# A change to a kernel

A Trainium2 kernel in raw Bass. Each change is traced through the code before it is run; then its result is given, and at the end why.

## The inputs

From the reference program:

~~~python
D_MODEL = 1024
BATCH = 1
SEQ = 512
DEPTH = 2
DEC_BATCH = 8
DEC_SEQ = 8
PAST_LEN = 256
PAGE_SIZE = 128
N_HEADS = 4
HEAD_K = 128
HEAD_V = 128
MIX_W = N_HEADS * HEAD_V
N_BRANCH = 4
CHUNK = 64
CONV_W = 4
GDN_CONV_CH = 3 * MIX_W
DIFF_DK = 64
Q_BLOCK = 128
N_KEYS = 128
N_EXPERTS = N_KEYS * N_KEYS
PEER_HEADS = 8
PEER_DK = 128
PEER_TOPK = 16
PEER_BLOCK = 256
EPS = 1e-6
SPLIT_SIZES = (MIX_W, MIX_W, MIX_W, MIX_W,
               MIX_W, MIX_W, MIX_W, MIX_W,
               GDN_CONV_CH, MIX_W, N_HEADS, N_HEADS,
               N_HEADS * 2 * DIFF_DK, N_HEADS * 2 * DIFF_DK, MIX_W,
               N_BRANCH * D_MODEL)
N_IN = sum(SPLIT_SIZES)
kernel_name = 'hybrid_retention_hgrn2_gdn_diffattn_peer_step'
~~~

The reference program's inputs, by name, type and shape:

~~~text
x_prompt: float32 [1, 512, 1024]
x_sample: float32 [8, 8, 1024]
state_ret: float32 [2, 8, 4, 128, 128]
state_hgrn: float32 [2, 8, 4, 128, 128]
state_gdn: float32 [2, 8, 4, 128, 128]
state_gdn_conv: float32 [2, 8, 3, 1536]
cache_k: float32 [2, 20, 128, 4, 2, 64]
cache_v: float32 [2, 20, 128, 4, 128]
page_table: int32 [8, 2]
norm_mix: float32 [2, 1024]
w_in: float32 [2, 1024, 11784]
ret_norm: float32 [2, 512]
hgrn_lb_logits: float32 [2, 512]
hgrn_norm: float32 [2, 512]
gdn_conv: float32 [2, 4, 1536]
gdn_a_log: float32 [2, 4]
gdn_dt_bias: float32 [2, 4]
gdn_norm: float32 [2, 512]
diff_q_norm: float32 [2, 64]
diff_k_norm: float32 [2, 64]
diff_lambda: float32 [2, 4, 64]
diff_norm: float32 [2, 512]
w_branch: float32 [2, 4, 512, 1024]
w_out: float32 [2, 1024, 1024]
norm_ffn: float32 [2, 1024]
peer_wq: float32 [2, 1024, 2048]
peer_keys: float32 [2, 8, 2, 128, 128]
peer_u: float32 [2, 16384, 1024]
peer_v: float32 [2, 16384, 1024]
~~~

## The kernel

This version passes the check below. Parts that the changes do not touch are left out, as marked.

~~~python
from contextlib import ExitStack, contextmanager
import numpy as np
import concourse.bass as bass
from concourse import mybir
F32 = mybir.dt.float32
F32R = mybir.dt.float32r
F16 = mybir.dt.float16
U32 = mybir.dt.uint32
I32 = mybir.dt.int32
ALU = mybir.AluOpType
ACT = mybir.ActivationFunctionType
AX_X = mybir.AxisListType.X
P = 128
# ... lines 14 to 16 left out
SEQ = 512
DEC_B, DEC_T = 8, 8
NS = DEC_B * DEC_T
N = SEQ + NS
TILES = 5
NP_ = TILES * P
HALF = N // 2
# ... lines 24 to 30 left out
DK = 64
EPS = 1e-6
K_SCALE = float(P) ** -0.5
S_SCALE = float(DK) ** -0.5
PH_HEADS = 8
TOPK = 16
NKEY = 128
FAR = 1e30
BANK = 512
G_SCALE = 4096.0
# ... lines 41 to 66 left out
L_NM, L_NF = 0, KD
# ... lines 68 to 87 left out
    def link(instruction):
        count[0] += 1
        instruction.then_inc(sem, 1)
        engine.wait_ge(sem, count[0])
    return link
def bank(T, b, width=BANK):
    return T.ps[:, b * BANK:b * BANK + width]
# ... lines 95 to 110 left out
def pe_ahead(nc, pe, T, s, slots, u, b, banks=1):
# ... lines 112 to 118 left out
        last = nc.tensor.matmul(bank(T, b)[:, 0:HALF], T.wr[:, slot, k, :], T.xn[:, k, a * HALF:(a + 1) * HALF],
                                start=(k == 0), stop=(k == KD - 1))
    last.then_inc(s["ahead"], 1)
def load_tile(sp, T, s, l, h, column, slot, after=0):
# ... lines 123 to 125 left out
def act_take(nc, act, T, s, u, b, dst, func=ACT.Copy, scale=1.0, dst_minus=None):
    cols = slice(u % 2 * HALF, (u % 2 + 1) * HALF)
# ... lines 128 to 130 left out
    nc.scalar.activation(dst[:, cols], bank(T, b)[:, 0:HALF], func, scale=scale).then_inc(s["taken"], 1)
def pe_value_tile(nc, T, t, b):
    for k in range(KD):
        last = nc.tensor.matmul(bank(T, b)[:, 0:2 * P], tile(T.xn[:, k, :], t), T.wtm[:, k, :],
                                start=(k == 0), stop=(k == KD - 1))
# ... lines 136 to 139 left out
def norm_stage(nc, T, l, first):
# ... lines 141 to 143 left out
    with stage(nc, *names) as (block, s):
# ... lines 145 to 154 left out
        def _(act):
# ... lines 156 to 159 left out
            act.wait_ge(s["summed"], 1)
            nc.scalar.activation(T.rs, halves(T, 0), ACT.Ln, bias=T.eps, scale=1.0 / D).then_inc(s["scaled"], 1)
            act.wait_ge(s["scaled"], 1)
            nc.scalar.activation(T.rs, T.rs, ACT.Exp, scale=-0.5).then_inc(s["rooted"], 1)
            if not first:
                for k in range(KD):
                    act.wait_ge(s["normed"], k + 1)
                    nc.scalar.copy(T.xh[:, k, :], T.xn[:, k, 0:N]).then_inc(s["high"], 1)
            if first:
# ... lines 169 to 174 left out
                nc.scalar.activation(T.ga2, T.ga2, ACT.Exp, scale=-1.0).then_inc(s["sp_exp"], 1)
# ... lines 176 to 182 left out
        def _(pe):
# ... lines 184 to 186 left out
            wide_product(nc, T, 0, lambda k: T.ones, lambda k: T.sq[:, k, :], KD).then_inc(s["summed"], 1)
# ... lines 188 to 198 left out
        def _(dve):
# ... lines 200 to 204 left out
            g0 = L_NM if first else L_NF
# ... lines 206 to 216 left out
            if first:
                lp = T.pl[:, L_LAM:L_LAM + 4 * DK].rearrange("p (a b d) -> p a b d", a=2, b=2)
                link(nc.vector.tensor_tensor(T.lprod, lp[:, :, 0, :], lp[:, :, 1, :], ALU.mult))
                nc.vector.tensor_reduce(T.lam[:, 0:2], T.lprod, AX_X, ALU.add).then_inc(s["lam_ready"], 1)
# ... lines 221 to 228 left out
                nc.vector.tensor_tensor(T.ga, ab[:, :, 0:H],
                                        T.pl[:, L_DT:L_DT + H].unsqueeze(1).to_broadcast([P, TILES, H]),
                                        ALU.add).then_inc(s["a_ready"], 1)
                dve.wait_ge(s["sp_exp"], 1)
                nc.vector.tensor_scalar(T.ga2, T.ga2, 1.0, None, ALU.add).then_inc(s["sp_in"], 1)
# ... lines 234 to 240 left out
def first_head_stage(nc, T, l):
    with stage(nc, *W_SEMS, *AHEAD, "hc_in", "values_in", "valued", "copied") as (block, s):
# ... lines 243 to 263 left out
        def _(act):
            for u in range(6):
                act_take(nc, act, T, s, u, u % 2, T.ret[u // 2], ACT.Silu if u >= 4 else ACT.Copy)
            for t in range(TILES):
                act.wait_ge(s["valued"], t + 1)
                nc.scalar.copy(T.vt[:, t, 0:2 * P], bank(T, 2 + t)[:, 0:2 * P]).then_inc(s["copied"], 1)
# ... lines 270 to 272 left out
        last = nc.tensor.matmul(T.ps[:, t * P:(t + 1) * P], T.kt[:, t, :], values(t), start=True, stop=True)
# ... lines 274 to 278 left out
        last = nc.tensor.matmul(bank(T, 2 + a), T.kt[0:NS, 4, :],
                                T.vx[0:NS, 4 * a:4 * a + 4, :], start=True, stop=True)
    last.then_inc(s["u_sample"], 1)
def pe_outputs(nc, pe, T, s, values, q_prompt, q_sample):
    for t in range(4):
        o = T.ps[:, 4 * BANK + t * P:4 * BANK + (t + 1) * P]
        nc.tensor.matmul(o, values(t), tile(T.sc, t), start=True, stop=(t == 0))
        if t:
            nc.tensor.matmul(o, T.st[:, t, :], tile(q_prompt, t), start=False, stop=True)
    nc.tensor.matmul(bank(T, 5, P), values(4), tile(T.sc, 4), start=True, stop=False)
    for b in range(DEC_B):
        last = nc.tensor.matmul(bank(T, 5)[:, b * DEC_T:(b + 1) * DEC_T], T.s_in[:, b, :],
                                q_sample[:, SEQ + b * DEC_T:SEQ + (b + 1) * DEC_T],
                                start=False, stop=(b == DEC_B - 1))
    last.then_inc(s["o_ready"], 1)
def dve_spread_values(nc, T, s, values):
    nc.vector.tensor_tensor(T.vx[0:NS], values.unsqueeze(1).to_broadcast([NS, DEC_B, P]),
                            T.general[0:NS, C_BS:C_BS + DEC_B].unsqueeze(2).to_broadcast([NS, DEC_B, P]),
                            ALU.mult).then_inc(s["vx_ready"], 1)
def dve_prompt_states(nc, dve, T, s, link, decay):
    dve.wait_ge(s["u_prompt"], 1)
    link(nc.vector.tensor_copy(T.st[:, 1, :], T.ps[:, 0:P]))
    for t in range(1, 4):
        op = nc.vector.scalar_tensor_tensor(out=T.st[:, t + 1, :], in0=T.st[:, t, :], scalar=decay[:, t:t + 1],
                                            in1=T.ps[:, t * P:(t + 1) * P], op0=ALU.mult, op1=ALU.add)
# ... lines 304 to 306 left out
def dve_sample_states(nc, dve, T, s, link, decay):
    dve.wait_ge(s["s_loaded"], 16)
    link(nc.vector.tensor_tensor(T.s_new[:], T.s_in[:], decay.unsqueeze(2).to_broadcast([P, DEC_B, P]), ALU.mult))
    dve.wait_ge(s["u_sample"], 1)
    nc.vector.tensor_tensor(T.s_new[:], T.s_new[:],
                            T.ps[:, 2 * BANK:4 * BANK].rearrange("p (s v) -> p s v", s=DEC_B),
                            ALU.add).then_inc(s["s_ready"], 1)
# ... lines 314 to 322 left out
def act_root(nc, act, T, s):
    act.wait_ge(s["o_summed"], 1)
    nc.scalar.activation(T.rs, halves(T, 6), ACT.Ln, bias=T.eps, scale=1.0 / P).then_inc(s["o_mean"], 1)
    act.wait_ge(s["o_mean"], 1)
    nc.scalar.activation(T.rs, T.rs, ACT.Exp, scale=-0.5).then_inc(s["o_root"], 1)
# ... lines 328 to 333 left out
    link(nc.vector.scalar_tensor_tensor(out=two(out), in0=two(bank(T, 4, N)), scalar=gain, in1=T.rs,
                                        op0=ALU.mult, op1=ALU.mult))
# ... lines 336 to 341 left out
def retention_stage(nc, T, l, h, slot):
# ... lines 343 to 345 left out
    with stage(nc, *W_SEMS, *AHEAD, "small_in", "scored", "turned", "sc_ready", *FINISH, *STATES) as (block, s):
# ... lines 347 to 375 left out
        def _(act):
            def take(u):
                b = 1 if u < 3 else 1 - u % 2
                if u < 2:
                    act_take(nc, act, T, s, u, b, hq, scale=K_SCALE)
# ... lines 381 to 392 left out
        def _(dve):
# ... lines 394 to 396 left out
            nc.vector.tensor_tensor(T.kt[:], bank(T, 6, NP_).rearrange("p (t k) -> p t k", t=TILES),
                                    T.hc[:, H_KD:H_KD + TILES].unsqueeze(2).to_broadcast([P, TILES, P]),
# ... lines 399 to 407 left out
def act_take_gdn(nc, act, T, s, u, b):
# ... lines 409 to 414 left out
    if a == 0:
        nc.scalar.copy(xp[:, 3:3 + HALF], bank(T, b)[:, 0:HALF]).then_inc(s["taken"], 1)
    else:
        nc.scalar.copy(xp[:, 3 + HALF:3 + SEQ], bank(T, b)[:, 0:SEQ - HALF])
        nc.scalar.copy(history(xp)[:, :, 3:3 + DEC_T],
                       bank(T, b)[:, SEQ - HALF:HALF].rearrange("p (s t) -> p s t", s=DEC_B)).then_inc(s["taken"], 1)
def hgrn_stage(nc, T, l, h, slot):
# ... lines 422 to 427 left out
    with stage(nc, *W_SEMS, *AHEAD, "lb_in", "lb_exp", "level_v", "level_a", "scored", "masked_",
# ... lines 429 to 442 left out
        def _(pe):
# ... lines 444 to 447 left out
            for t in range(TILES):
# ... lines 449 to 452 left out
                for i in range(n):
                    lhs, rhs = (ke[0], q) if i == 0 else (ke[i - 1], qf[i - 1])
                    last = nc.tensor.matmul(T.ps[:, b * BANK + i * P:b * BANK + (i + 1) * P],
# ... lines 456 to 472 left out
        def _(act):
# ... lines 474 to 476 left out
            for r in range(LEVELS):
# ... lines 478 to 480 left out
                nc.scalar.copy(blocks(qf[r + 1], r)[:, :, 0, :], blocks(qf[r], r)[:, :, 0, :])
                nc.scalar.copy(blocks(ke[r + 1], r)[:, :, 1, :], blocks(ke[r], r)[:, :, 1, :]).then_inc(s["level_a"], 1)
# ... lines 483 to 491 left out
        def _(dve):
# ... lines 493 to 498 left out
            link(nc.vector.tensor_reduce(lb[:, 2:3], lb[:, 0:2], AX_X, ALU.add))
            link(nc.vector.reciprocal(lb[:, 2:3], lb[:, 2:3]))
            link(nc.vector.tensor_scalar(lb[:, 0:2], lb[:, 0:2], lb[:, 2:3], None, ALU.mult))
            link(nc.vector.tensor_tensor(lb[:, 1:2], lb[:, 0:1], lb[:, 1:2], ALU.add))
            link(nc.vector.tensor_tensor(lb[:, 1:2], lb[:, 1:2], lb[:, 0:1], ALU.subtract))
            link(nc.vector.tensor_tensor(lb[:, 1:2], lb[:, 1:2], T.pl[:, L_LB:L_LB + 1], ALU.mult))
            link(nc.vector.tensor_scalar(lb[:, 3:4], lb[:, 1:2], -1.0, 1.0, ALU.mult, ALU.add))
            link(nc.vector.tensor_scalar(fd, f, lb[:, 3:4], lb[:, 1:2], ALU.mult, ALU.add))
# ... lines 507 to 510 left out
            for r in range(LEVELS):
# ... lines 512 to 517 left out
                wide = lambda c: pair[:, :, c].unsqueeze(2).to_broadcast([P, nb, 1 << r])
# ... lines 519 to 524 left out
                dve.sem_inc(s["level_v"], 1)
# ... lines 526 to 529 left out
            for t in range(TILES):
# ... lines 531 to 533 left out
                nc.vector.tensor_tensor(masked[:, 0:n * P], T.ps[:, b * BANK:b * BANK + n * P],
                                        T.general[:, C_MSK:C_MSK + n * P], ALU.mult).then_inc(s["masked_"], 1)
                dve.wait_ge(s["masked_"], t + 1)
                link(nc.vector.tensor_reduce(tile(T.sc, t), masked[:, 0:n * P].rearrange("p (m i) -> p i m", m=n),
                                             AX_X, ALU.add))
                dve.sem_inc(s["sc_ready"], 1)
# ... lines 540 to 545 left out
def gdn_stage(nc, T, l, h, slot, more):
# ... lines 547 to 557 left out
    col, ecol, tcol, kcol, becol = (T.cols[:, i * TILES:(i + 1) * TILES] for i in range(5))
    d8 = T.cols[:, 5 * TILES:5 * TILES + DEC_B]
# ... lines 560 to 565 left out
    with stage(nc, *W_SEMS, *AHEAD, *names, *FINISH, *STATES) as (block, s):
# ... lines 567 to 590 left out
        def _(pe):
# ... lines 592 to 599 left out
            one = lambda c: bank(T, 6)[:, c:c + 1]
            for t in range(TILES):
                nc.tensor.matmul(one(t), ut(t), T.lgh[:, t, :], start=True, stop=True)
                total = T.ones if t < 4 else T.general[:, C_BLK:C_BLK + P]
                nc.tensor.matmul(one(TILES + t), total, T.lgh[:, t, :], start=True, stop=True)
# ... lines 605 to 691 left out
        def _(act):
            def take(u):
                if u < 4:
                    act_take(nc, act, T, s, u, 3 if u == 1 else 7, T.att[u // 2])
                else:
                    act_take(nc, act, T, s, u, 7 if u < 10 else u - 10, T.ret[u // 2 - 3],
                             ACT.Silu if u >= 10 else ACT.Copy)
            take(0)
            take(1)
            for c, dst in enumerate((q, k, v)):
                act.wait_ge(s["conv_done"], c + 1)
                nc.scalar.activation(dst[:, 0:N], dst[:, 0:N], ACT.Silu).then_inc(s["silu_done"], 1)
# ... lines 704 to 706 left out
            for c, src in enumerate((q, k)):
                nc.scalar.activation(sq[c][:, 0:N], src[:, 0:N], ACT.Square).then_inc(s["sq_done"], 1)
# ... lines 709 to 711 left out
            for c in range(2):
                act.wait_ge(s["ss_ln"], c + 1)
                nc.scalar.activation(sq[c][:, 0:N], sq[c][:, 0:N], ACT.Exp, scale=-0.5).then_inc(s["ss_root"], 1)
            act.wait_ge(s["ahead"], 5)
            nc.scalar.copy(T.vt[:, 0:4, 2 * P:3 * P], bank(T, 7).rearrange("p (t v) -> p t v", t=4)
# ... lines 717 to 727 left out
            nc.scalar.copy(rt, bank(T, 4, NP_)).then_inc(s["rt_ready"], 1)
            for r in range(1, LEVELS):
                n = TILES if r < 3 else 4
                act.wait_ge(s["w_done"], r)
                nc.scalar.copy(wz[:, 0:n * P], bank(T, 0, n * P)).then_inc(s["w_out"], 1)
                if r == 1:
                    act.wait_ge(s["ahead"], 6)
                    nc.scalar.copy(T.vt[:, 4, 2 * P:3 * P], bank(T, 7, P)).then_inc(s["taken"], 1)
# ... lines 736 to 740 left out
            nc.scalar.copy(kss[:, 0:NS], bank(T, 4)[:, 0:NS]).then_inc(s["kss_copied"], 1)
            for t in range(TILES):
                act.wait_ge(s["delta_done"], t + 1)
                nc.scalar.copy(tile(delta, t), bank(T, 1, P)).then_inc(s["delta_ready"], 1)
# ... lines 745 to 753 left out
        def _(dve):
            link = chained(dve, s["chain_v"])
            wide = lambda ap: ap.unsqueeze(2).to_broadcast([P, TILES, P])
            link(nc.vector.tensor_copy(T.lgh, T.logg[:, :, bass.ds(h, 1)]))
            link(nc.vector.tensor_copy(T.bth, T.beta[:, :, bass.ds(h, 1)]))
# ... lines 759 to 763 left out
            for c, dst in enumerate((q, k, v)):
                tap = lambda j: T.ph[:, Q_CONV + 4 * c + j:Q_CONV + 4 * c + j + 1]
                ds = dst[:, SEQ:N].rearrange("p (s t) -> p s t", s=DEC_B)
                nc.vector.tensor_scalar(dst[:, 0:SEQ], xp[c][:, 0:SEQ], tap(0), None, ALU.mult)
                link(nc.vector.tensor_scalar(ds, hist(c)[:, :, 0:DEC_T], tap(0), None, ALU.mult))
                for j in range(1, 4):
                    nc.vector.scalar_tensor_tensor(out=dst[:, 0:SEQ], in0=xp[c][:, j:j + SEQ], scalar=tap(j),
                                                   in1=dst[:, 0:SEQ], op0=ALU.mult, op1=ALU.add)
                    link(nc.vector.scalar_tensor_tensor(out=ds, in0=hist(c)[:, :, j:j + DEC_T], scalar=tap(j),
                                                        in1=ds, op0=ALU.mult, op1=ALU.add))
                dve.sem_inc(s["conv_done"], 1)
            for c, dst in enumerate((q, k)):
                dve.wait_ge(s["ss_root"], c + 1)
                nc.vector.scalar_tensor_tensor(out=dst[:, 0:N], in0=dst[:, 0:N], scalar=K_SCALE if c == 0 else 1.0,
# ... lines 778 to 783 left out
            dve.sem_inc(s["cols_done"], 1)
            link(nc.vector.tensor_tensor(kcol, tcol, col, ALU.subtract))
            dve.sem_inc(s["small_done"], 1)
# ... lines 787 to 800 left out
            dve.sem_inc(s["sc_ready"], 1)
            spread = lambda i, n=TILES: mask(i).unsqueeze(1).to_broadcast([P, n, P])
            link(nc.vector.tensor_tensor(tiled(rr), tiled(bmat), spread(1), ALU.mult))
            link(nc.vector.scalar_tensor_tensor(out=tiled(rr), in0=tiled(rr), scalar=-1.0, in1=spread(0),
                                                op0=ALU.mult, op1=ALU.add))
            dve.sem_inc(s["r1_ready"], 1)
# ... lines 807 to 813 left out
            for r in range(1, LEVELS):
# ... lines 815 to 820 left out
                dve.sem_inc(s["rt_ready"], 1)
                if r == LEVELS - 1:
                    dve.sem_inc(s["level_done"], 1)
# ... lines 824 to 827 left out
            for t in range(4):
                if t == 0:
                    nc.vector.tensor_copy(tile(xr, 0), tile(bv, 0)).then_inc(s["x_ready"], 1)
                else:
                    dve.wait_ge(s["ks_done"], t)
                    nc.vector.scalar_tensor_tensor(out=tile(xr, t), in0=bank(T, 0, P), scalar=becol[:, t:t + 1],
                                                   in1=tile(bv, t), op0=ALU.mult, op1=ALU.add).then_inc(s["x_ready"], 1)
# ... lines 835 to 837 left out
                else:
                    nc.vector.scalar_tensor_tensor(out=T.st[:, t + 1, :], in0=T.st[:, t, :], scalar=tcol[:, t:t + 1],
                                                   in1=bank(T, 6, P), op0=ALU.mult, op1=ALU.add).then_inc(s["st_step"], 1)
                dve.wait_ge(s["st_step"], t + 1)
            dve.sem_inc(s["st_ready"], 1)
            dve.wait_ge(s["kss_turned"], 1)
            nc.vector.scalar_tensor_tensor(out=tile(xr, 4), in0=bank(T, 5, P), scalar=becol[:, 4:5],
                                           in1=tile(bv, 4), op0=ALU.mult, op1=ALU.add).then_inc(s["x_ready"], 1)
# ... lines 846 to 849 left out
def attention_stage(nc, T, l, h, slot, more):
# ... lines 851 to 860 left out
    mx, sm = T.cols[:, 0:2], T.cols[:, 2:4]
# ... lines 862 to 867 left out
    with stage(nc, *names, *FINISH) as (block, s):
        s["w"] = [None, None, s["w2"], s["w3"]]
        @block.sync
        def _(sp):
# ... lines 872 to 880 left out
            with sp.Fori(0, DEC_B * PAGES) as i:
                page = sp.value_load(T.pt[0:1, bass.ds(i, 1)], min_val=0, max_val=N_PHYS - 1)
                sp.dma_start(kc[:, bass.ds(i * PAGE, PAGE)], T.d["cache_k"][l, page, h]).then_inc(s["kv_in"], 16)
                sp.dma_start(vc[:, bass.ds(i * PAGE, PAGE)], T.d["cache_v"][l, page, h]).then_inc(s["kv_in"], 16)
# ... lines 885 to 893 left out
        def _(pe):
# ... lines 895 to 907 left out
            def scores(t, c):
                if t:
                    pe.wait_ge(s["biased"], 2 * (t - 1) + c + 1)
                rows = slice(c * DK, (c + 1) * DK)
                nc.tensor.matmul(bank(T, c)[:, 0:(t + 1) * P], tile(q, t)[rows], k[rows, 0:(t + 1) * P],
# ... lines 913 to 960 left out
        def _(act):
            def copy_values(t):
                act.wait_ge(s["valued"], t + 1)
                nc.scalar.copy(T.vt[:, t, 0:2 * P], bank(T, 3)[:, 0:2 * P]).then_inc(s["copied"], 1)
            for c, src in enumerate((q, k)):
                nc.scalar.activation(sq[c][:, 0:N], src[:, 0:N], ACT.Square).then_inc(s["sq_done"], 1)
            if more:
                copy_values(0)
            for c in range(2):
                act.wait_ge(s["ss_done"], c + 1)
                nc.scalar.activation(two(sq[c]), halves(T, 4 + 2 * c), ACT.Ln, bias=T.eps, scale=1.0 / DK
                                     ).then_inc(s["ss_ln"], 1)
            for c in range(2):
                act.wait_ge(s["ss_ln"], c + 1)
                nc.scalar.activation(sq[c][:, 0:N], sq[c][:, 0:N], ACT.Exp, scale=-0.5).then_inc(s["ss_root"], 1)
            if more:
                copy_values(1)
            for i, (t, c) in enumerate(rounds):
# ... lines 979 to 981 left out
                nc.scalar.activation(prob[c][:, 0:(t + 1) * P], score[c][:, 0:(t + 1) * P], ACT.Exp,
                                     bias=mx[:, c:c + 1], scale=S_SCALE, accum_out=sm[:, c:c + 1]).then_inc(s["exped"], 1)
                if c == 1:
# ... lines 985 to 987 left out
                    nc.scalar.copy(at[:, 0:(t + 1) * P], bank(T, 2)[:, 0:(t + 1) * P]).then_inc(s["at_ready"], 1)
# ... lines 989 to 991 left out
            nc.scalar.activation(prob[0][:, 0:PAST + NS], score[0][:, 0:PAST + NS], ACT.Exp, bias=mx[:, 0:1],
                                 scale=S_SCALE, accum_out=sm[:, 0:1]).then_inc(s["exped"], 1)
# ... lines 994 to 997 left out
            nc.scalar.copy(at[:, 0:PAGES * NS], bank(T, 2)[:, 0:PAGES * NS]).then_inc(s["s_at"], 1)
            nc.scalar.copy(at[0:NS, PAGES * NS:(PAGES + 1) * NS],
# ... lines 1000 to 1003 left out
        def _(dve):
            link = chained(dve, s["chain_v"])
            for c, dst in enumerate((q, k)):
                dve.wait_ge(s["ss_root"], c + 1)
                nc.vector.scalar_tensor_tensor(out=dst[:, 0:N], in0=dst[:, 0:N],
# ... lines 1009 to 1012 left out
            def softmax_input(i, c, dist, src, n):
                if i >= 2:
                    dve.wait_ge(s["exped"], min(i, 8) - 1 if i < 8 else 8)
                nc.vector.scalar_tensor_tensor(out=score[c][:, 0:n], in0=dist, scalar=slope, in1=src,
                                               op0=ALU.mult, op1=ALU.add).then_inc(s["biased"], 1)
# ... lines 1018 to 1036 left out
            nc.vector.tensor_tensor(qm.rearrange("p (a t) -> p a t", t=NS),
                                    q[:, SEQ:N].unsqueeze(1).to_broadcast([P, 2 * (DEC_B + 1), NS]),
# ... lines 1039 to 1048 left out
            link(nc.vector.tensor_tensor(T.cols[:, 4:5], T.ph[:, Q_DN:Q_DN + 1], T.pl[:, L_OL:L_OL + 1], ALU.mult))
            dve_finish(nc, dve, T, s, link, T.cols[:, 4:5], slot, None)
# ... lines 1051 to 1055 left out
def merge_stage(nc, T, l):
    with stage(nc, "w_even", "w_odd", "w_free", "gated", "sig_done", "added", "chain_v") as (block, s):
        w_in = (s["w_even"], s["w_odd"])
# ... lines 1059 to 1065 left out
        def _(pe):
            pe.sem_inc(s["w_free"], 2)
# ... lines 1068 to 1085 left out
        def _(dve):
            dve.sem_inc(s["added"], 2)
            with dve.Fori(0, KD) as m:
                for b in range(4):
# ... lines 1090 to 1095 left out
                    else:
# ... lines 1097 to 1100 left out
                        out = T.ma if b < 3 else two(T.mt[:, bass.ds(m, 1), :].rearrange("p a n -> p (a n)"))
                        nc.vector.tensor_tensor(out, T.ma, T.sg[i], ALU.add).then_inc(s["added"], 1)
def out_stage(nc, T, l):
    with stage(nc, "w_even", "w_odd", "x_in", "produced", "added", "x_out") as (block, s):
        w_in = (s["w_even"], s["w_odd"])
# ... lines 1106 to 1116 left out
        def _(pe):
            pe.sem_inc(s["produced"], 2)
# ... lines 1119 to 1125 left out
        def _(dve):
            dve.sem_inc(s["added"], 2)
            dve.wait_ge(s["x_in"], 16)
            with dve.Fori(0, KD // 2) as g:
                for i in range(2):
                    dve.wait_ge(s["produced"], 2 * g + i + 3)
                    row = two(T.h[:, bass.ds(2 * g + i, 1), :].rearrange("p a n -> p (a n)"))
                    nc.vector.tensor_tensor(row, row, halves(T, 2 * i), ALU.add).then_inc(s["added"], 1)
# ... lines 1134 to 1137 left out
CH = 32
CHUNKS = N // CH
GT = 8
BEATS = CH // GT
# ... lines 1142 to 1152 left out
def split_product(nc, T, out, slot, a):
    cols = slice(a * HALF, (a + 1) * HALF)
    for k in range(KD):
        for wp, xp in ((T.wh, T.xh), (T.wh, T.xl), (T.wl, T.xh)):
            last = nc.tensor.matmul(out, wp[:, slot, k, :], xp[:, k, cols],
                                    start=(k == 0 and wp is T.wh and xp is T.xh),
                                    stop=(k == KD - 1 and wp is T.wl))
    return last
def lookup_stage(nc, T, l):
    LOW = -3.0e38
    LOOPS = CHUNKS // 2
# ... lines 1164 to 1170 stand in the diff
        w_out = (s["w_even"], s["w_odd"])
        @block.gpsimd
        def _(pool):
            nc.gpsimd.iota(T.iota[:], pattern=[[1, P]], base=0, channel_multiplier=0,
                           allow_small_or_imprecise_dtypes=True).then_inc(s["counted"], 1)
        @block.sync
        def _(sp):
# ... lines 1178 to 1202 left out
            def beats(cc, last):
                for i in range(2):
                    for b in range(BEATS):
                        k = 8 * cc + BEATS * i + b
                        at = BEATS * i + b
# ... lines 1208 to 1212 left out
                                         ).then_inc(raw_in[slot], 16)
                        sp.wait_ge(s["drained"], TILES_STATIC + k + 2)
                        if b:
                            sp.dma_start(T.d["gd"][U_STATIC // 4 + 2 * cc + i, :, b - 1], T.go[:, b - 1]
                                         ).then_inc(g_out[b - 1], 16)
# ... lines 1218 to 1224 stand in the diff
                beats(cc, False)
            beats(LOOPS - 1, True)
            sp.wait_ge(s["drained"], TILES_ALL + 2)
            sp.dma_start(T.d["gd"][HALVES - 1, :, 3], T.go[:, 3]).then_inc(g_out[3], 16)
# ... lines 1229 to 1233 left out
        def _(pe):
            def product(n, par, slot):
                pe.wait_ge(s["low"], n + 1)
                pe.wait_ge(s["drained"], n + 1)
                for a in range(2):
                    last = split_product(nc, T, bank(T, 2 * par + a)[:, 0:HALF], slot, a)
                last.then_inc(s["used"], 1)
            def scores(j):
                pe.wait_ge(s["keys_in"], 16)
                pe.wait_ge(s["drained"], query_tile(j) + 3)
                pe.wait_ge(s["kept"], j + 1)
                for t in range(TILES):
                    last = nc.tensor.matmul(tile(bank(T, 4 + 2 * (j % 2), NP_), t), tile(T.qt[j % 2], t),
                                            T.keys[:, j, :], start=True, stop=True)
# ... lines 1248 to 1261 stand in the diff
                    scores(is_query[n - 1])
            pe.wait_ge(s["found"], 1)
            for z in range(3):
                if z == 2:
# ... lines 1266 to 1269 left out
            def beats(cc):
                for i in range(2):
                    for b in range(BEATS):
                        k = 8 * cc + BEATS * i + b
                        product(TILES_STATIC + k, b % 2, b % WRING)
                        sums(k, b % 2)
            with pe.Fori(0, LOOPS) as cc:
                beats(cc)
        @block.scalar
        def _(act):
# ... lines 1280 to 1286 stand in the diff
                nc.scalar.copy(T.wh[:, slot], T.raw[:, slot]).then_inc(s["high"], 1)
            def keep(j):
                act.wait_ge(s["scored"], j + 1)
                h = j // 2
                if h >= 2:
                    act.wait_ge(s["topped"], h - 1)
                nc.scalar.copy(T.scr[:, h % 2, :, j % 2, :], bank(T, 4 + 2 * (j % 2), NP_).rearrange(
                    "p (t k) -> p t k", t=TILES)).then_inc(s["kept"], 1)
            act.sem_inc(s["used"], WRING)
            for n in range(LEAD):
                high(n, n // WRING + 1, n % WRING)
            for n in range(TILES_STATIC):
# ... lines 1299 to 1302 left out
                src = halves(T, 2 * (n % 2))
                if n in is_query:
# ... lines 1305 to 1307 left out
                    nc.scalar.copy(two(T.qt[j % 2]), src).then_inc(s["drained"], 1)
                else:
# ... lines 1310 to 1312 left out
                    nc.scalar.activation(two(T.go[:, r % 4]), src, ACT.Gelu).then_inc(s["drained"], 1)
# ... lines 1314 to 1316 left out
            def beats(cc, last):
                for i in range(2):
                    for b in range(BEATS):
                        k = 8 * cc + BEATS * i + b
                        n = TILES_STATIC + k
                        if not last or BEATS * i + b + LEAD < 8:
                            more = (TILES_STATIC + BEATS * i + b + LEAD) // WRING + 1
                            high(n + LEAD, 2 * cc + more, (b + LEAD) % WRING)
                        act.wait_ge(s["used"], n + WRING + 1)
                        act.wait_ge(g_out[b], 16 * (2 * cc) + 16 * (U_STATIC // 4 + i))
# ... lines 1327 to 1338 stand in the diff
                beats(cc, False)
# ... lines 1340 to 1346 stand in the diff
            link = chained(dve, s["chain_v"])
            v = nc.vector
            def low(n, slot):
                dve.wait_ge(s["high"], n + 1)
                nc.vector.tensor_tensor(T.wl[:, slot], T.raw[:, slot], T.wh[:, slot].bitcast(F32),
                                        ALU.subtract).then_inc(s["low"], 1)
            def lows(first, count):
# ... lines 1354 to 1360 stand in the diff
                for r in range(2):
                    part = slice(8 * r, 8 * r + 8)
                    v.memset(T.spare, 0.0)
                    for j in rows:
                        last = v.max(values[:, j, part], scores[:, j, :])
# ... lines 1366 to 1369 left out
                    for j in rows:
# ... lines 1371 to 1374 left out
                    if r == 0:
                        v.memset(T.spare, 0.0)
                        for j in rows:
# ... lines 1378 to 1380 left out
            shape = [P, TILES, TOPK, TOPK]
            flat = lambda ap: ap.rearrange("p t k -> p (t k)")
            iota = T.iota[:, 0:TOPK].unsqueeze(1).to_broadcast([P, TILES * TOPK, TOPK])
            for h in range(PH_HEADS):
# ... lines 1385 to 1389 left out
                dve.sem_inc(s["topped"], 1)
                nc.vector.tensor_copy(T.i1f, T.i1u)
                side = T.t1.rearrange("p (t z) a -> p t z a", z=2)
                link(nc.vector.tensor_tensor(
                    T.cand.rearrange("p t (a b) -> p t a b", a=TOPK), side[:, :, 0, :].unsqueeze(3).to_broadcast(shape),
                    side[:, :, 1, :].unsqueeze(2).to_broadcast(shape), ALU.add))
# ... lines 1396 to 1404 left out
                for z, place in enumerate((T.paf, T.pbf)):
                    link(nc.vector.tensor_tensor(eq, flat(place).unsqueeze(2).to_broadcast([P, TILES * TOPK, TOPK]),
                                                 iota, ALU.is_equal))
                    link(nc.vector.tensor_tensor(eq4, eq4, sidei[:, :, z, :].unsqueeze(2).to_broadcast(shape), ALU.mult))
                    link(nc.vector.tensor_reduce(T.found[:, z, :, h * TOPK:(h + 1) * TOPK], eq4, AX_X, ALU.add))
# ... lines 1410 to 1412 left out
            rows = [P, TILES * PH_HEADS, TOPK]
            link(nc.vector.tensor_copy(T.gs, t2[:, :, 0]))
            nc.vector.tensor_tensor(t2, t2, T.gs.unsqueeze(2).to_broadcast(rows), ALU.subtract
                                    ).then_inc(s["exp_in"], 1)
            dve.wait_ge(s["exped"], 1)
            link(nc.vector.tensor_reduce(T.gs, t2, AX_X, ALU.add))
            link(nc.vector.reciprocal(T.gs, T.gs))
            link(nc.vector.scalar_tensor_tensor(
                out=T.found[:, 2].rearrange("p t (h k) -> p (t h) k", k=TOPK), in0=t2, scalar=G_SCALE,
                in1=T.gs.unsqueeze(2).to_broadcast(rows), op0=ALU.mult, op1=ALU.mult))
            dve.sem_inc(s["found"], 1)
            lows(n, 1)
            for z in range(3):
                dve.wait_ge(s["turned"], z + 1)
                nc.vector.tensor_copy(T.ix[:, z, :], bank(T, 4 + 2 * (z % 2), NP_)).then_inc(s["tail"], 1)
# ... lines 1428 to 1452 stand in the diff
def value_stage(nc, T, l):
    LOOPS = BLOCKS // 2 - 1
    TOTAL = STEPS * BLOCKS
    with stage(nc, "h_in", "h_out", "w0", "w1", "g0", "g1", "v0", "v1", "v2", "v3", "weighed", "a_high", "a_low",
               "v_high", "v_low", "v_used", "evicted") as (block, s):
        w_in = (s["w0"], s["w1"])
        g_in = (s["g0"], s["g1"])
        v_in = (s["v0"], s["v1"], s["v2"], s["v3"])
        @block.sync
        def _(sp):
# ... lines 1463 to 1494 left out
            for g in range(2):
                rows = slice(4 * g, 4 * g + 4)
                sp.wait_ge(s["evicted"], 12 + 6 * (2 * BLOCKS - 2 + g) + 6)
                sp.dma_start(T.d["xs"][rows].rearrange("m p n -> p m n"), T.h[:, rows]).then_inc(s["h_out"], 16)
                sp.dma_start(T.d["y"][rows].rearrange("m p n -> p m n"), T.h[:, rows]).then_inc(s["h_out"], 16)
            sp.wait_ge(s["h_out"], 64)
        @block.tensor
        def _(pe):
            def step(p, b, x):
# ... lines 1504 to 1509 left out
                for m in range(4):
                    if first:
                        pe.wait_ge(s["evicted"], 6 * q + (6, 7, 9, 10)[m])
# ... lines 1513 to 1528 left out
        def _(act):
            act.sem_inc(s["v_used"], 4)
            def v_high(p, x):
# ... lines 1532 to 1534 left out
                nc.scalar.copy(T.vh[:, x % 4], T.vr[:, x % 4]).then_inc(s["v_high"], 1)
            def a_high(p, b, row):
                act.wait_ge(s["weighed"], 2 * p + row // 4 + 1)
                nc.scalar.copy(T.gh[:, b * ROWS + row, :], T.gb[:, row // 4, row % 4, :]).then_inc(s["a_high"], 1)
# ... lines 1539 to 1556 left out
        def _(dve):
            dve.sem_inc(s["evicted"], 12)
            def weigh(p, part):
                dve.wait_ge(w_in[part], 16 * p + 16)
                dve.wait_ge(g_in[part], 16 * p + 16)
                rows = T.gb[:, part].rearrange("p r (c n) -> p r c n", n=CH)
                nc.vector.tensor_tensor(rows, rows, T.wb[:, part].rearrange("p c r n -> p r c n"), ALU.mult
# ... lines 1564 to 1568 left out
                                        ALU.subtract).then_inc(s["a_low"], 1)
            def v_low(p, x):
                dve.wait_ge(s["v_high"], STEPS * p + x + 1)
                nc.vector.tensor_tensor(T.vl[:, x % 4], T.vr[:, x % 4], T.vh[:, x % 4].bitcast(F32),
                                        ALU.subtract).then_inc(s["v_low"], 1)
# ... lines 1574 to 1589 stand in the diff
            for x in range(LEAD):
                v_low(0, x)
            weigh(0, 1)
            for row in range(2, ROWS):
                a_low(0, 0, row)
# ... lines 1595 to 1615 left out
def program(nc, d):
    T = Memory()
    T.d = d
    with ExitStack() as keep:
        def sb(ctx, name, shape, dt=F32, side=None):
            return ctx.enter_context(nc.sbuf_tensor(name, shape, dt, side=side))
        T.ps = keep.enter_context(nc.psum_tensor("ps", [P, 8 * BANK], F32))
        core = sb(keep, "core", [P, 2, P])
        T.ident, T.ones = core[:, 0, :], core[:, 1, :]
        T.eps = sb(keep, "eps", [P, 1])[:]
# ... lines 1626 to 1636 left out
        with nc.Fori(0, DEPTH) as l, ExitStack() as layer:
            with ExitStack() as ctx:
# ... lines 1639 to 1643 left out
                with ExitStack() as sub:
# ... lines 1645 to 1658 left out
                    T.cols = sb(sub, "cols", [P, 40])
# ... lines 1660 to 1667 left out
                    T.lgh = small[:, 96:101].unsqueeze(2)
                    T.bth = small[:, 104:109].unsqueeze(2)
# ... lines 1670 to 1700 left out
                    norm_stage(nc, T, l, False)
            with ExitStack() as ctx:
                T.raw = sb(ctx, "raw", [P, WRING, KD, P])
                T.wh = sb(ctx, "wh", [P, WRING, KD, P], F32R)
                T.wl = sb(ctx, "wl", [P, WRING, KD, P], F32R)
# ... lines 1706 to 1714 stand in the diff
                qt = sb(ctx, "qt", [P, 2, NP_])
                T.qt = [qt[:, i, :] for i in range(2)]
                T.scr = sb(ctx, "scr", [P, 2, TILES, 2, NKEY])
                T.t1 = sb(ctx, "t1", [P, 2 * TILES, TOPK])[:]
                T.i1u = sb(ctx, "i1u", [P, 2 * TILES, TOPK], U32)[:]
# ... lines 1720 to 1732 left out
            with ExitStack() as ctx:
                T.h = sb(ctx, "h3", [P, KD, N])
                T.wb = sb(ctx, "wb", [P, 2, CHUNKS, 4, CH])
# ... lines 1736 to 1742 left out
def br_slot(b, h):
    return bass.ds(4 * b + h, 1)
# ... lines 1745 to 1800 left out
def lay_out(i):
# ... lines 1802 to 1808 left out
    kt = lambda m: m.reshape(m.shape[0], KD, P, -1).transpose(0, 2, 1, 3)
# ... lines 1810 to 1815 left out
    cols = (rq, rk, rg, hq, hf, hg, gq, gk, gv, gg, dq, dk, dv)
    a["w_cm"] = c(np.stack([np.stack([kt(w[:, :, at(o, h)]) for o in cols], 1) for h in range(H)], 1))
# ... lines 1818 to 1857 left out
def kernel(**inputs):
# ... lines 1859 to 1863 left out
    for name, a in arrays.items():
        d[name] = nc.dram_tensor(f"in_{name}", a.shape, mybir.dt.from_np(a.dtype), kind="ExternalInput").ap()
    for name, shape in _OUTS.items():
        d[name] = nc.dram_tensor(f"out_{name}", shape, F32, kind="ExternalOutput").ap()
    d["xs"] = nc.dram_tensor("residual", (KD, P, N), F32, kind="Internal").ap()
    d["wd"] = nc.dram_tensor("coefficients", (HALVES, P, CHUNKS, 4, CH), F32, kind="Internal").ap()
# ... lines 1870 to 1884 left out
~~~

## The check

Each version is built for the chip and then run in the instruction-level simulator with its race detector on. The run must end, and the outputs must be finite and agree with the reference within bounds. A version can fail by a data race, a semaphore race, a deadlock, NaN or inf, wrong values, a read of memory that it has not written, or a refusal by the build. The simulator fills memory that was never written with NaN and refuses most reads of bytes that still belong to an earlier tile.

## Change 1, to the kernel above

~~~diff
--- before.py
+++ after.py
@@ -1164,7 +1164,7 @@
     is_query = {query_tile(j): j for j in range(2 * PH_HEADS)}
     with stage(nc, "raw0", "raw1", "raw2", "raw3", "keys_in", "high", "low", "used", "drained", "scored", "kept",
                "topped", "zeroed", "counted", "cast", "chain_v", "exp_in", "exped", "found", "turned", "tail",
-               "g0", "g1", "g2", "g3", "idx_ready", "eq_ready", "rows", "summed", "evicted", "w_even", "w_odd"
+               "g0", "g1", "g2", "g3", "idx_ready", "eq_ready", "rows", "summed", "halved", "evicted", "w_even", "w_odd"
                ) as (block, s):
         raw_in = (s["raw0"], s["raw1"], s["raw2"], s["raw3"])
         g_out = (s["g0"], s["g1"], s["g2"], s["g3"])
@@ -1218,7 +1218,7 @@
                         else:
                             sp.dma_start(T.d["gd"][U_STATIC // 4 + 2 * cc + i - 1, :, 3], T.go[:, 3]
                                          ).then_inc(g_out[3], 16)
-                    sp.wait_ge(s["evicted"], 2 * BEATS * (2 * cc + i) + 2 * BEATS + 4)
+                    sp.wait_ge(s["evicted"], BEATS * (2 * cc + i) + BEATS + 1)
                     sp.dma_start(T.d["wd"][:, :, 2 * cc + i].rearrange("b p r n -> p b (r n)"),
                                  T.wt[:, i].rearrange("p (b r) n -> p b (r n)", r=4)).then_inc(w_out[i], 16)
             with sp.Fori(0, LOOPS - 1) as cc:
@@ -1248,14 +1248,12 @@
                 last.then_inc(s["scored"], 1)
             def sums(k, par):
                 pe.wait_ge(s["rows"], k + 1)
-                pe.wait_ge(s["evicted"], 2 * k + 2)
+                pe.wait_ge(s["evicted"], k + 1)
                 for g in range(GT):
-                    out = bank(T, 4 + 2 * par + g // 4)[:, g % 4 * P:(g % 4 + 1) * P]
-                    for z in range(2):
-                        last = nc.tensor.matmul(out, T.oh[:, par, 0, g], T.oh[:, par, 1 + z, g],
-                                                start=(z == 0), stop=(z == 1))
-                    if g % 4 == 3:
-                        last.then_inc(s["summed"], 1)
+                    out = bank(T, 4 + g // 2)[:, g % 2 * 2 * P:(g % 2 + 1) * 2 * P]
+                    last = nc.tensor.matmul(out.rearrange("p (z e) -> p z e", z=2), T.oh[:, par, 0, g // 2, :, g % 2],
+                                            T.oh[:, par, 1:3, g // 2, :, g % 2], start=True, stop=True)
+                last.then_inc(s["summed"], 1)
             for n in range(TILES_STATIC):
                 product(n, n % 2, n % WRING)
                 if n - 1 in is_query:
@@ -1280,7 +1278,6 @@
             act.wait_ge(s["zeroed"], 1)
             act.sem_inc(s["drained"], 2)
             act.sem_inc(s["kept"], 2)
-            act.sem_inc(s["evicted"], 4)
             def high(n, loads, slot):
                 act.wait_ge(raw_in[slot], 16 * loads)
                 act.wait_ge(s["used"], n + 1)
@@ -1327,12 +1324,13 @@
                         nc.scalar.activation(two(T.go[:, b]), halves(T, 2 * (b % 2)), ACT.Gelu).then_inc(s["drained"], 1)
                         if b == 0:
                             act.wait_ge(w_out[i], 16 * cc + 16)
+                        act.wait_ge(s["summed"], k + 2)
                         for z in range(2):
-                            act.wait_ge(s["summed"], 2 * k + z + 5)
                             cols = slice(GT * b + 4 * z, GT * b + 4 * z + 4)
-                            nc.scalar.activation(T.wt[:, i, :, cols].rearrange("p e n -> p n e"),
-                                                 bank(T, 4 + 2 * (b % 2) + z).rearrange("p (n e) -> p n e", n=4),
-                                                 ACT.Copy, scale=1.0 / G_SCALE).then_inc(s["evicted"], 1)
+                            last = nc.scalar.copy(T.wt[:, i, :, cols].rearrange("p e n -> p n e"),
+                                                  T.ps[:, (4 + 2 * z) * BANK:(6 + 2 * z) * BANK].rearrange(
+                                                      "p (t z e) -> p t z e", t=4, z=2)[:, :, 0, :])
+                        last.then_inc(s["halved"], 1)
             act.sem_inc(w_out[0], 16)
             act.sem_inc(w_out[1], 16)
             with act.Fori(0, LOOPS - 1) as cc:
@@ -1340,7 +1338,8 @@
             beats(LOOPS - 1, True)
         @block.vector
         def _(dve):
-            dve.sem_inc(s["summed"], 4)
+            dve.sem_inc(s["evicted"], 1)
+            dve.sem_inc(s["summed"], 1)
             for i in range(2):
                 last = nc.vector.memset(T.qt[i], 0.0)
             last.then_inc(s["zeroed"], 1)
@@ -1354,7 +1353,7 @@
                 for n in range(first, first + count):
                     low(n, n % WRING)
             dve.wait_ge(s["counted"], 1)
-            link(nc.vector.tensor_copy(T.iota_x, T.iota[:]))
+            link(nc.vector.tensor_copy(T.iota_x[:], T.iota[:].unsqueeze(2).to_broadcast([P, P, 2])))
             lows(0, LEAD + 1)
             def best(values, idx, scores, n, plan):
                 rows = range(scores.shape[1])
@@ -1428,25 +1427,37 @@
             dve.wait_ge(s["tail"], 3)
             nc.vector.tensor_tensor(T.ix[:, 3, :], bank(T, 4, NP_), T.ix[:, 2, :], ALU.subtract).then_inc(s["tail"], 1)
             dve.wait_ge(s["tail"], 4)
+            def pick(c, i):
+                nc.vector.tensor_copy(T.ck[:, i], T.ix[:, :, bass.ds(c * CH, CH)]).then_inc(s["idx_ready"], 1)
+                dve.wait_ge(s["idx_ready"], c + 1)
+            def one_hots(k, i, b):
+                o = b % 2
+                shape = [P, GT // 2, P, 2]
+                numbers = T.iota_x[:].unsqueeze(1).to_broadcast(shape)
+                one = lambda z: T.ck[:, i, z, GT * b:GT * (b + 1)].rearrange("p (q r) -> p q r", r=2).unsqueeze(2
+                                                                            ).to_broadcast(shape)
+                nc.vector.tensor_tensor(T.eq2[:, o], numbers, one(1), ALU.is_equal).then_inc(s["eq_ready"], 1)
+                nc.vector.tensor_tensor(T.oh[:, o, 0], numbers, one(0), ALU.is_equal)
+                dve.wait_ge(s["eq_ready"], k + 1)
+                nc.vector.tensor_tensor(T.oh[:, o, 1], T.eq2[:, o], one(2), ALU.mult)
+                nc.vector.tensor_tensor(T.oh[:, o, 2], T.eq2[:, o], one(3), ALU.mult).then_inc(s["rows"], 1)
+            pick(0, 0)
+            one_hots(0, 0, 0)
             def beats(cc, last):
                 for i in range(2):
-                    nc.vector.tensor_copy(T.ck[:, i], T.ix[:, :, bass.ds((2 * cc + i) * CH, CH)]
-                                          ).then_inc(s["idx_ready"], 1)
-                    dve.wait_ge(s["idx_ready"], 2 * cc + i + 1)
                     for b in range(BEATS):
                         k = 8 * cc + BEATS * i + b
-                        o = b % 2
-                        one = lambda z: T.ck[:, i, z, GT * b:GT * (b + 1)].unsqueeze(2).to_broadcast([P, GT, P])
-                        numbers = T.iota_x.unsqueeze(1).to_broadcast([P, GT, P])
-                        dve.wait_ge(s["summed"], 2 * k + 2)
-                        nc.vector.tensor_tensor(T.eq2[:, o], numbers, one(1), ALU.is_equal
-                                                ).then_inc(s["eq_ready"], 1)
-                        nc.vector.tensor_tensor(T.oh[:, o, 0], numbers, one(0), ALU.is_equal)
-                        dve.wait_ge(s["eq_ready"], k + 1)
-                        nc.vector.tensor_tensor(T.oh[:, o, 1], T.eq2[:, o], one(2), ALU.mult)
-                        nc.vector.tensor_tensor(T.oh[:, o, 2], T.eq2[:, o], one(3), ALU.mult).then_inc(s["rows"], 1)
+                        if not last or BEATS * i + b + 1 < 8:
+                            if b == BEATS - 1:
+                                pick(2 * cc + i + 1, 1 - i)
+                            dve.wait_ge(s["summed"], k + 1)
+                            one_hots(k + 1, i if b < BEATS - 1 else 1 - i, (b + 1) % BEATS)
                         if not last or BEATS * i + b + LEAD < 8:
                             low(TILES_STATIC + k + LEAD, (b + LEAD) % WRING)
+                        dve.wait_ge(s["halved"], k + 1)
+                        parts = T.ps[:, 4 * BANK:8 * BANK].rearrange("p (t z e) -> p t z e", t=GT, z=2)
+                        rows = T.wt[:, i, :, GT * b:GT * (b + 1)].rearrange("p e n -> p n e")
+                        nc.vector.tensor_tensor(rows, rows, parts[:, :, 1, :], ALU.add).then_inc(s["evicted"], 1)
             with dve.Fori(0, LOOPS - 1) as cc:
                 beats(cc, False)
             beats(LOOPS - 1, True)
@@ -1574,16 +1585,17 @@
             def evict(p, b, g):
                 dve.wait_ge(s["v_used"], STEPS * p + ROWS * g + ROWS + 4)
                 at = 6 * (2 * b + g)
+                add = lambda psum, dst: nc.vector.scalar_tensor_tensor(out=dst, in0=psum, scalar=1.0 / G_SCALE, in1=dst,
+                                                                       op0=ALU.mult, op1=ALU.add)
                 for pair in range(2):
                     m = 4 * g + 2 * pair
                     src = lambda j: bank(T, (at + 3 * pair + j) % 8)
                     dst = T.h[:, m, 0:320]
-                    nc.vector.tensor_tensor(dst, dst, src(0)[:, 0:320], ALU.add).then_inc(s["evicted"], 1)
+                    add(src(0)[:, 0:320], dst).then_inc(s["evicted"], 1)
                     dst = T.h[:, m:m + 2, 320:N]
-                    nc.vector.tensor_tensor(dst, dst, src(1).rearrange("p (m n) -> p m n", m=2), ALU.add
-                                            ).then_inc(s["evicted"], 1)
+                    add(src(1).rearrange("p (m n) -> p m n", m=2), dst).then_inc(s["evicted"], 1)
                     dst = T.h[:, m + 1, 0:320]
-                    nc.vector.tensor_tensor(dst, dst, src(2)[:, 0:320], ALU.add).then_inc(s["evicted"], 1)
+                    add(src(2)[:, 0:320], dst).then_inc(s["evicted"], 1)
             weigh(0, 0)
             for row in range(2):
                 a_low(0, 0, row)
@@ -1706,9 +1718,9 @@
                 T.go = sb(ctx, "go", [P, 4, N])
                 T.ix = sb(ctx, "ix", [P, 4, NP_], F16)
                 T.ck = sb(ctx, "ck", [P, 2, 4, CH], F16)
-                T.iota_x = sb(ctx, "iota_x", [P, P], F16)[:]
-                T.eq2 = sb(ctx, "eq2", [P, 2, GT, P], F16)
-                T.oh = sb(ctx, "oh", [P, 2, 3, GT, P], F16)
+                T.iota_x = sb(ctx, "iota_x", [P, P, 2], F16)
+                T.eq2 = sb(ctx, "eq2", [P, 2, GT // 2, P, 2], F16)
+                T.oh = sb(ctx, "oh", [P, 2, 3, GT // 2, P, 2], F16)
                 T.wt = sb(ctx, "wt", [P, 2, NKEY, CH])
                 T.iota = sb(ctx, "iota", [P, P])
                 T.keys = sb(ctx, "keys", [P, 2 * PH_HEADS, P])[:]
~~~

### Trace

**1. The diff by hunk.**
- Names: a semaphore `halved` is added to the lookup stage.
- SP: the `evicted` threshold before the `wd` store becomes `BEATS * (2 * cc + i) + BEATS + 1`.
- PE `sums`: one 256-column matmul per token into bank `4 + g // 2`; all of banks 4 to 7 every beat; one `summed` per beat.
- ACT: the initial `evicted` += 4 is gone; it copies the z=0 halves unscaled and increments `halved`.
- DVE: initial `evicted` += 1 and `summed` += 1; `iota_x` is doubled; `pick`/`one_hots` run a beat ahead; an in-place add of the z=1 halves increments `evicted`.
- `evict` in the value stage: multiplies by 1/G_SCALE while adding.
- Memory: `iota_x`, `eq2`, `oh` get pair-interleaved shapes.

**2. Shapes and layout.** `oh` is [P,2,3,4,128,2]. For token g the stationary operand `T.oh[:, par, 0, g // 2, :, g % 2]` is [P,128] with step 2, and the moving operand `1:3` is [P,2,128]. The output starts at column (4 + g//2)·512 + (g%2)·256, which equals 2048 + 256g. Token 7 ends at 4096, so each output stays within one bank and is 256 fp32 wide. The DVE view `(t z e)` with t=8, z=2, e=128 covers 2048 columns, giving token g at 256g and z at 128. The ACT view over banks 4+2z and 5+2z covers 1024 columns, tokens 4z to 4z+3, matching `cols`. `one(z)` splits eight tokens as (q r) with g = 2q + r, which agrees with g//2 and g%2.

**3. Operand legality.** `one` and `numbers` broadcast to [P,4,128,2], three free dims; the same stage already gives `tensor_tensor` a [P,TILES,TOPK,TOPK] broadcast. The add has one PSUM input and writes fp32 to SBUF. The `scalar_tensor_tensor` in `evict` has one PSUM input too. The Trainium skill's PSUM page allows at most one PSUM tensor input for VectorE, so both are legal. Step-2 weights lie within the fast-weight-load range of column steps, and fp16 starts are element-aligned.

**4. Does `start=True` on g=1 damage g=0 in the same bank?** The PSUM page states that `first_mm` clears bits over the bank and not data. No matmul accumulates any more, so the first token's 256 columns survive. The two z products are summed later by the DVE.

**5. `evicted`.** It starts at 1, and DVE beat k adds one. PE waits for k+1: k=0 needs 1 (initial), k=1 needs beat 0's add, k=71 needs beat 70's add. SP for half u waits for 4u+5: u=0 needs 5, i.e. beats 0 to 3; u=17 needs 73, i.e. all 72 beats. All increments come from DVE, in order.

**6. `summed`.** It starts at 1 from DVE. PE adds one per beat, its first only after `rows` ≥ 1, which DVE issues after the initial increment, so the increments are ordered. ACT waits for k+2, so sums(k) has finished. The increment sits on token 7's matmul; matmuls complete in program order. DVE waits for k+1 before `one_hots(k + 1, ...)`, so sums(k−1) is done. That call writes parity (k+1)%2, exactly the buffer sums(k−1) read. At k=0 buffer 1 has no reader and the initial 1 suffices.

**7. `halved`, and is the z=0 copy covered?** Only the z=1 copy carries the increment. ScalarE's queue is strict FIFO by the PSUM page, and `level_a` in the same file relies on the second of two copies likewise. DVE beat k waits for k+1 and then adds in place over identical access patterns. The z=0 columns are thus complete before the read.

**8. Bank conflicts.** Could ACT beat k+1 read banks 4 to 7 while DVE beat k reads them? ACT needs `summed` ≥ k+3, hence sums(k+1), which waits for `evicted` ≥ k+2, hence DVE's add of beat k. PE's writes have the same guard. Products use banks 0 to 3, as does the Gelu read `halves(T, 2 * (b % 2))`. At k=0, PE waits `rows` ≥ 1, which follows `tail` ≥ 4 on DVE, so the read of bank 4 into `ix[:, 3]` is finished.

**9. `wt` reuse.** ACT waits `w_out[i]` ≥ 16cc+16 at b=0: with the initial 16, cc=1 needs the first store landed. DVE's write comes after `halved`, so it inherits that order. The store waits on the add, and through it on ACT's copies.

**10. `pick`.** `pick(0, 0)` runs once. In the loop at b=3, c = 2cc+i+1 goes into buffer 1−i: cc=0,i=0 gives c=1, buffer 1; cc=0,i=1 gives c=2, buffer 0; cc=8,i=0 gives c=17, the last of 18 chunks, columns 544 to 575. The wait c+1 equals picks issued. At cc=8,i=1,b=3 the guard 8 < 8 is false, so nothing past the end is read. The overwritten buffer's last reader ran before sums of the preceding half, which `summed` has already confirmed. `eq_ready` counts likewise: call number k waits for k+1.

**11. Is there a cycle?** DVE beat k: sums(k−1), one_hots(k+1), low(n+LEAD), then halved(k). sums(k) needs rows from beat k−1 and the add of beat k−1, both earlier. ACT beat k starts with `high(n + LEAD)`, before its wait on sums(k), so DVE's `low` can proceed. product(n+1) needs low(n+1), issued by DVE before its `halved` wait in a beat no later than k for LEAD ≥ 1. SP at the end of a half waits for beat 4u+3, whose ACT part already needed the same raw tile as earlier. The raw-load lines 1208 to 1212 are left out; the tile required ahead of the wait is unchanged.

**12. Scale.** `wd` is now 4096 times larger. It enters only `weigh`, a product; the splits and matmuls are linear. Every visible add to `T.h` from PSUM passes through `add`, as psum·(1/4096) + dst. The declaration of `gh` is left out; `a_high`/`a_low` form a high/low split like `vh`, whose `bitcast(F32)` shows a 32-bit type, and a power of two then changes no mantissa.

**13. Space and names.** `eq2` and `oh` keep 4096 and 12288 bytes; `iota_x` grows from 256 to 512. `T.iota_x` loses its `[:]` and both uses add it. It is written through `link` before `one_hots(0, 0, 0)`.

**14. Weighing.** No counter, buffer or bank is off by one. The riskiest new access is the DVE add reading banks 4 to 7 after ACT; `dve.wait_ge(s["halved"], k + 1)` and PE's `evicted` ≥ k+1 close it. Residual doubt lies in strided matmul operands and left-out lines. The forecast is a pass.

Verdict before the run: it passes the check (chance of passing: 88 in 100).

### Result

The version deadlocked.

~~~text
DeadlockException: Deadlock detected!
simulate(): machine quiescent with 27 timeline(s) still parked — deadlock:
  core 0 I-10012: parked on SemWait { wait: SyncWait { sync_type: semaphore, id: 201, ant_name: Some("evicted"), wait_mode: sem_ge_reg, wait_value: None, wait_reg: Some("PE_tmp_10008") }, receive_overhead_ns: 29 }
  core 0 I-10689: parked on SemWait { wait: SyncWait { sync_type: semaphore, id: 199, ant_name: Some("summed"), wait_mode: sem_ge_reg, wait_value: None, wait_reg: Some("Activation_tmp_10686") }, receive_overhead_ns: 8 }
[cut]
~~~

## Trying a fix

The message parks PE on `evicted` and ACT on `summed`; it is cut before any DVE line, and its thresholds are in registers. In ACT's `beats(cc, last)` the change assigns `last = nc.scalar.copy(...)`. That overwrites the flag which the next beat tests in `if not last or BEATS * i + b + LEAD < 8`. After beat 0 the flag is an instruction, likely true, so the looped body omits `high` from beat m = 8 - LEAD on. DVE beat m then blocks in `low` on `high`, before its add. With `evicted` at m+1, PE finishes sums(m) and parks in sums(m+1), which needs m+2. `summed` is m+2, and ACT beat m+1 needs m+3: both printed waits. A repair must keep the flag intact, so the copy gets its own name. The printed DVE, PE and SP `beats` reassign no `last`.

~~~diff
--- before.py
+++ after.py
@@ -1328,8 +1328,8 @@
                         for z in range(2):
                             cols = slice(GT * b + 4 * z, GT * b + 4 * z + 4)
-                            last = nc.scalar.copy(T.wt[:, i, :, cols].rearrange("p e n -> p n e"),
+                            half = nc.scalar.copy(T.wt[:, i, :, cols].rearrange("p e n -> p n e"),
                                                   T.ps[:, (4 + 2 * z) * BANK:(6 + 2 * z) * BANK].rearrange(
                                                       "p (t z e) -> p t z e", t=4, z=2)[:, :, 0, :])
-                        last.then_inc(s["halved"], 1)
+                        half.then_inc(s["halved"], 1)
             act.sem_inc(w_out[0], 16)
             act.sem_inc(w_out[1], 16)
~~~

The flag stays False in every looped beat, so each one issues `high(n + LEAD, ...)`, DVE's `low` proceeds, and its add raises `evicted` for PE. The peeled pass keeps True and still stops at the last tile. No count or space changes. The deadlock came in the first loop pass, so later reuse of `wt`, `ck` and the banks and the scaled `evict` remain untried. Their recounted counters agree, which makes a pass likely. Chance of passing: 88 in 100.

The patched version passed the check.

The pass confirms that `high`, `low` and the add of beats 8 - LEAD and later no longer stall, and that the counters hold through the peeled pass; the patched version was not run on a chip. The patch cures the fault by renaming alone. It gives up no overlap and no part of the change. `LEAD` is set in lines that are left out, so the number of the beat that stalls first is known only as 8 - LEAD. That an instruction object counts as true in the guard is inferred; the pass after the renaming agrees with it. The scaled `evict` and the paired matmul were not tested alone.

## Why change 1 failed

The rule is Python scoping: a parameter assigned anywhere in a function is one local name, and a later trip of an unrolled `for` reads the new value. It comes from the language and from `def beats(cc, last):`, not from the hardware. Before the change, the scalar block's copy loop chained `.then_inc(s["evicted"], 1)` to each activation and bound no name to its result, so the flag survived.

On a chip (not run) the increments would be equally absent; the Trainium skill's hang-debugging page lists unsatisfiable semaphore waits as a cause of hangs.

The trace in hindsight. Step 11 went wrong: "ACT beat k starts with `high(n + LEAD)`, before its wait on sums(k), so DVE's `low` can proceed." It treated the call as unconditional and did not read its guard `if not last or BEATS * i + b + LEAD < 8`, which stands in the scalar block's unchanged lines.

Step 7 discussed which of the two copies carries `halved`, yet did not ask what else `last` names in that function. Writing the added assignment next to `def beats(cc, last):` and running the first loop pass by hand shows it.

The counts in steps 5, 6 and 10 recount correctly, and the patched version's pass bears them out, but they assume that every beat gets its `high`. Step 14's "No counter, buffer or bank is off by one" left out the `high` counter, which falls short. Step 12's "Every visible add to `T.h` from PSUM passes through `add`" is true only of the value stage: `out_stage` adds `halves(T, 2 * i)` to a row of `T.h` without it. That slip did no harm, since no printed line scales that sum by `G_SCALE`.

To carry over. When a change assigns a result inside a helper that builds instructions, check that the name is not a parameter or flag that a guard reads on a later unrolled trip. Then count the instructions each engine emits under that guard.
